# New PE filler operands (a rounded fp32 tile and a bf16 triangular tile), their set-up on Pool, and the start-up filler matmuls around the modulation rows

A Trainium2 kernel in raw Bass, reviewed for correctness before it was run.

## The reference

~~~python
import math
import jax
import jax.numpy as jnp
from jax import lax
import numpy as np
import jax, jax.numpy as jnp
D_MODEL = 1024
BATCH = 1
SEQ = 512
DEPTH = 1
N_MOD = 6
EPS = 1e-6
GM_CHUNK = 128
GM_HEAD = 128
GM_GROUPS = D_MODEL // GM_HEAD
GM_WIDTH = GM_GROUPS * GM_HEAD
SSM_INNER = 2 * D_MODEL
SSM_HEAD_DIM = 64
SSM_HEADS = SSM_INNER // SSM_HEAD_DIM
SSM_GROUPS = 8
SSM_STATE = 128
SSM_CONV = 4
SSM_CHUNK = 128
CONV_DIM = SSM_INNER + 2 * SSM_GROUPS * SSM_STATE
D_FF = 4 * D_MODEL
IN_SIZES = (GM_WIDTH, GM_WIDTH, SSM_INNER, CONV_DIM, SSM_HEADS, D_MODEL, D_MODEL)
IN_WIDTH = sum(IN_SIZES)
def _split_offsets(sizes):
    offs, acc = [], 0
    for s in sizes[:-1]:
        acc += s
        offs.append(acc)
    return offs
def rms_norm(x, w=None):
    xf = x.astype(jnp.float32)
    y = xf * lax.rsqrt(jnp.mean(jnp.square(xf), axis=-1, keepdims=True) + EPS)
    if w is not None:
        y = y * w.astype(jnp.float32)
    return y.astype(x.dtype)
def gated_group_rms_norm(y, z, w, groups):
    g = y.astype(jnp.float32) * jax.nn.silu(z.astype(jnp.float32))
    gs = g.reshape(*g.shape[:-1], groups, -1)
    gs = gs * lax.rsqrt(jnp.mean(jnp.square(gs), axis=-1, keepdims=True) + EPS)
    return (gs.reshape(g.shape) * w.astype(jnp.float32)).astype(y.dtype)
def sgu_branch(u, v, norm_w, ws, bs):
    b, s, _ = v.shape
    u = jax.nn.gelu(u)
    v = rms_norm(jax.nn.gelu(v), norm_w)
    vc = v.reshape(b, s // GM_CHUNK, GM_CHUNK, GM_GROUPS, GM_HEAD)
    causal = jnp.tril(jnp.ones((GM_CHUNK, GM_CHUNK), dtype=bool))
    ws_c = jnp.where(causal[None], ws, jnp.zeros_like(ws))
    sv = jnp.einsum('gij,bnjgd->bnigd', ws_c, vc) + bs.T[None, None, :, :, None]
    return u * sv.reshape(b, s, GM_WIDTH)
def ssd_scan(xs, dt, A, Bm, Cm):
    b, s, h, p = xs.shape
    g, n = Bm.shape[-2], Bm.shape[-1]
    hpg = h // g
    q = SSM_CHUNK
    nc = s // q
    def to_chunks(t):
        return jnp.swapaxes(t.reshape(b, nc, q, *t.shape[2:]), 0, 1)
    xdt = (xs.astype(jnp.float32) * dt[..., None]).reshape(b, s, g, hpg, p)
    a = (dt * A).reshape(b, s, g, hpg)
    causal = jnp.tril(jnp.ones((q, q), dtype=bool))
    def step(state, inp):
        x_c, a_c, B_c, C_c = inp
        cum = jnp.cumsum(a_c, axis=1)
        cum_t = jnp.moveaxis(cum, 1, -1)
        seg = cum_t[..., :, None] - cum_t[..., None, :]
        decay = jnp.exp(jnp.where(causal, seg, -jnp.inf))
        cb = jnp.einsum('bign,bjgn->bgij', C_c, B_c)
        y_intra = jnp.einsum('bgij,bghij,bjghp->bighp', cb, decay, x_c)
        y_inter = jnp.einsum('bign,bghpn->bighp', C_c, state) * jnp.exp(cum)[..., None]
        last = cum[:, -1]
        w_end = jnp.exp(last[:, None] - cum)
        new_state = state * jnp.exp(last)[..., None, None] + jnp.einsum(
            'bjgn,bjgh,bjghp->bghpn', B_c, w_end, x_c)
        return new_state, y_intra + y_inter
    state0 = jnp.zeros((b, g, hpg, p, n), jnp.float32)
    _, ys = lax.scan(step, state0, (to_chunks(xdt), to_chunks(a),
                                    to_chunks(Bm.astype(jnp.float32)),
                                    to_chunks(Cm.astype(jnp.float32))))
    return jnp.swapaxes(ys, 0, 1).reshape(b, s, h, p)
def ssd_branch(z, xbc, dt_raw, conv_w, conv_b, dt_bias, a_log, d_skip, norm_w):
    b, s, _ = xbc.shape
    xbc = lax.conv_general_dilated(
        xbc, conv_w[:, None, :], window_strides=(1,), padding=[(SSM_CONV - 1, 0)],
        dimension_numbers=('NWC', 'WIO', 'NWC'), feature_group_count=CONV_DIM) + conv_b
    xbc = jax.nn.silu(xbc)
    gn = SSM_GROUPS * SSM_STATE
    xs = xbc[..., :SSM_INNER].reshape(b, s, SSM_HEADS, SSM_HEAD_DIM)
    Bm = xbc[..., SSM_INNER:SSM_INNER + gn].reshape(b, s, SSM_GROUPS, SSM_STATE)
    Cm = xbc[..., SSM_INNER + gn:].reshape(b, s, SSM_GROUPS, SSM_STATE)
    dt = jax.nn.softplus(dt_raw.astype(jnp.float32) + dt_bias.astype(jnp.float32))
    A = -jnp.exp(a_log.astype(jnp.float32))
    y = ssd_scan(xs, dt, A, Bm, Cm)
    y = y + xs.astype(jnp.float32) * d_skip.astype(jnp.float32)[:, None]
    y = y.reshape(b, s, SSM_INNER).astype(z.dtype)
    return gated_group_rms_norm(y, z, norm_w, SSM_GROUPS)
def first_inputs(seed: int = 0) -> dict:
    key = jax.random.key(seed)
    ks = jax.random.split(key, 22)
    f = jnp.float32
    L = DEPTH
    def nrm(k, shape, fan_in):
        return jax.random.normal(k, shape, f) * (fan_in ** -0.5)
    x = jax.random.normal(ks[0], (BATCH, SEQ, D_MODEL), f)
    c = jax.random.normal(ks[1], (BATCH, D_MODEL), f)
    w_mod = 0.5 * nrm(ks[2], (L, D_MODEL, N_MOD * D_MODEL), D_MODEL)
    b_mod = 0.01 * jax.random.normal(ks[3], (L, N_MOD * D_MODEL), f)
    w_in = nrm(ks[4], (L, D_MODEL, IN_WIDTH), D_MODEL)
    gm_norm_w = 1.0 + 0.05 * jax.random.normal(ks[5], (L, GM_WIDTH), f)
    gm_ws = nrm(ks[6], (L, GM_GROUPS, GM_CHUNK, GM_CHUNK), GM_CHUNK)
    gm_bs = 1.0 + 0.1 * jax.random.normal(ks[7], (L, GM_GROUPS, GM_CHUNK), f)
    conv_w = nrm(ks[8], (L, SSM_CONV, CONV_DIM), SSM_CONV)
    conv_b = 0.01 * jax.random.normal(ks[9], (L, CONV_DIM), f)
    dt0 = jnp.exp(jax.random.uniform(ks[10], (L, SSM_HEADS), f,
                                     minval=math.log(1e-3), maxval=math.log(1e-1)))
    dt_bias = dt0 + jnp.log(-jnp.expm1(-dt0))
    a_log = jnp.log(jax.random.uniform(ks[11], (L, SSM_HEADS), f, minval=1.0, maxval=16.0))
    d_skip = 1.0 + 0.1 * jax.random.normal(ks[12], (L, SSM_HEADS), f)
    ssm_norm_w = 1.0 + 0.05 * jax.random.normal(ks[13], (L, SSM_INNER), f)
    w_branch_gm = nrm(ks[14], (L, GM_WIDTH, D_MODEL), GM_WIDTH)
    w_branch_ssm = nrm(ks[15], (L, SSM_INNER, D_MODEL), SSM_INNER)
    w_out = nrm(ks[16], (L, D_MODEL, D_MODEL), D_MODEL)
    w_ff1 = nrm(ks[17], (L, D_MODEL, D_FF), D_MODEL)
    w_ff2 = nrm(ks[18], (L, D_FF, D_MODEL), D_FF)
    final_norm_w = 1.0 + 0.05 * jax.random.normal(ks[19], (D_MODEL,), f)
    return {'x': x, 'c': c, 'w_mod': w_mod, 'b_mod': b_mod, 'w_in': w_in,
            'gm_norm_w': gm_norm_w, 'gm_ws': gm_ws, 'gm_bs': gm_bs,
            'conv_w': conv_w, 'conv_b': conv_b, 'dt_bias': dt_bias, 'a_log': a_log,
            'd_skip': d_skip, 'ssm_norm_w': ssm_norm_w, 'w_branch_gm': w_branch_gm,
            'w_branch_ssm': w_branch_ssm, 'w_out': w_out, 'w_ff1': w_ff1,
            'w_ff2': w_ff2, 'final_norm_w': final_norm_w}
def first_block(x, c, w_mod, b_mod, w_in, gm_norm_w, gm_ws, gm_bs, conv_w, conv_b,
              dt_bias, a_log, d_skip, ssm_norm_w, w_branch_gm, w_branch_ssm, w_out,
              w_ff1, w_ff2, final_norm_w):
    c_act = jax.nn.silu(c)
    offs = _split_offsets(IN_SIZES)
    for l in range(DEPTH):
        mod = (c_act @ w_mod[l] + b_mod[l])[:, None, :]
        sh1, sc1, g1, sh2, sc2, g2 = jnp.split(mod, N_MOD, axis=-1)
        h = rms_norm(x) * (1.0 + sc1) + sh1
        proj = h @ w_in[l]
        u, v, z, xbc, dt_raw, gate_a, gate_b = jnp.split(proj, offs, axis=-1)
        y_a = sgu_branch(u, v, gm_norm_w[l], gm_ws[l], gm_bs[l])
        y_b = ssd_branch(z, xbc, dt_raw, conv_w[l], conv_b[l], dt_bias[l], a_log[l],
                         d_skip[l], ssm_norm_w[l])
        mixed = (jax.nn.sigmoid(gate_a) * (y_a @ w_branch_gm[l])
                 + jax.nn.sigmoid(gate_b) * (y_b @ w_branch_ssm[l]))
        x = x + g1 * (mixed @ w_out[l])
        h2 = rms_norm(x) * (1.0 + sc2) + sh2
        x = x + g2 * (jnp.square(jax.nn.relu(h2 @ w_ff1[l])) @ w_ff2[l])
    return rms_norm(x, final_norm_w)
CHUNK = 64
D_MIX = D_MODEL
D_POOL = D_MIX // 2
POOL_WINDOWS = (2, 4, 8, 16)
N_POOL_GROUPS = len(POOL_WINDOWS)
POOL_GROUP = D_POOL // N_POOL_GROUPS
D_RWKV = D_MIX - D_POOL
RWKV_HEAD = 64
N_RWKV_HEADS = D_RWKV // RWKV_HEAD
DECAY_LORA = 64
AAA_LORA = 64
D_SHIFT = 3 * D_RWKV + DECAY_LORA + AAA_LORA
D_IN = 2 * D_POOL + D_SHIFT + D_RWKV
NORM_EPS = 1e-6
GN_EPS = 64e-5
def rmsnorm(x, gain):
    x32 = x.astype(jnp.float32)
    inv = lax.rsqrt(jnp.mean(x32 * x32, axis=-1, keepdims=True) + NORM_EPS)
    return (x32 * inv * gain.astype(jnp.float32)).astype(x.dtype)
def multi_scale_pool(u, pool_w, pool_scale):
    B, S, _ = u.shape
    u32 = u.astype(jnp.float32).reshape(B, S, N_POOL_GROUPS, POOL_GROUP)
    cs = jnp.cumsum(u32, axis=1)
    cs0 = jnp.concatenate([jnp.zeros_like(cs[:, :1]), cs], axis=1)
    pos = jnp.arange(S)
    outs = []
    for g, w in enumerate(POOL_WINDOWS):
        hi = cs[:, :, g]
        lo = jnp.concatenate([jnp.zeros((B, w - 1, POOL_GROUP), jnp.float32),
                              cs0[:, :S + 1 - w, g]], axis=1)
        cnt = jnp.minimum(pos + 1, w).astype(jnp.float32)[None, :, None]
        outs.append((hi - lo) / cnt - u32[:, :, g])
    pooled = jnp.stack(outs, axis=2)
    mixed = jnp.einsum('bsgc,gcd->bsgd', pooled, pool_w.astype(jnp.float32))
    return (mixed.reshape(B, S, D_POOL) * pool_scale.astype(jnp.float32)).astype(u.dtype)
def rwkv7_time_mix(feat, w0, w_up, a0, a_up, k_k, k_a, r_k, gn_gain, gn_bias):
    B, S, _ = feat.shape
    H, N = N_RWKV_HEADS, RWKV_HEAD
    f = feat.astype(jnp.float32)
    r = f[..., :D_RWKV]
    k = f[..., D_RWKV:2 * D_RWKV]
    v = f[..., 2 * D_RWKV:3 * D_RWKV]
    w_lr = f[..., 3 * D_RWKV:3 * D_RWKV + DECAY_LORA]
    a_lr = f[..., 3 * D_RWKV + DECAY_LORA:]
    ww = w0.astype(jnp.float32) + jnp.tanh(w_lr) @ w_up.astype(jnp.float32)
    decay = jnp.exp(-jnp.exp(-jax.nn.softplus(-ww) - 0.5))
    a = jax.nn.sigmoid(a0.astype(jnp.float32) + a_lr @ a_up.astype(jnp.float32))
    heads = lambda t: t.reshape(B, S, H, N)
    kk = heads(k * k_k.astype(jnp.float32))
    kk = kk / jnp.maximum(jnp.sqrt(jnp.sum(kk * kk, axis=-1, keepdims=True)), 1e-12)
    k = k * (1.0 + (a - 1.0) * k_a.astype(jnp.float32))
    r, k, v, decay, a = heads(r), heads(k), heads(v), heads(decay), heads(a)
    def step(state, inp):
        r_t, k_t, v_t, w_t, kk_t, a_t = inp
        sa = jnp.einsum('bhvk,bhk->bhv', state, -kk_t)
        state = (state * w_t[:, :, None, :]
                 + sa[..., None] * (kk_t * a_t)[:, :, None, :]
                 + v_t[..., None] * k_t[:, :, None, :])
        y_t = jnp.einsum('bhvk,bhk->bhv', state, r_t)
        return state, y_t
    tm = lambda t: jnp.moveaxis(t, 1, 0)
    state0 = jnp.zeros((B, H, N, N), jnp.float32)
    _, y = lax.scan(step, state0, (tm(r), tm(k), tm(v), tm(decay), tm(kk), tm(a)))
    y = jnp.moveaxis(y, 0, 1)
    mu = jnp.mean(y, axis=-1, keepdims=True)
    var = jnp.mean(jnp.square(y - mu), axis=-1, keepdims=True)
    y = (y - mu) * lax.rsqrt(var + GN_EPS)
    y = y * gn_gain.astype(jnp.float32).reshape(H, N) + gn_bias.astype(jnp.float32).reshape(H, N)
    bonus = jnp.sum(r * k * r_k.astype(jnp.float32), axis=-1, keepdims=True) * v
    return (y + bonus).reshape(B, S, D_RWKV)
def second_inputs(seed: int = 0) -> dict:
    key = jax.random.key(seed)
    ks = jax.random.split(key, 20)
    f32 = jnp.float32
    nrm = lambda k, shape, s: jax.random.normal(k, shape, f32) * s
    x = jax.random.normal(ks[0], (BATCH, SEQ, D_MODEL), f32)
    norm_gain = 1.0 + nrm(ks[1], (DEPTH, D_MODEL), 0.05)
    w_in = nrm(ks[2], (DEPTH, D_MODEL, D_IN), D_MODEL ** -0.5)
    pool_w = nrm(ks[3], (DEPTH, N_POOL_GROUPS, POOL_GROUP, POOL_GROUP), POOL_GROUP ** -0.5)
    pool_scale = 1.0 + nrm(ks[4], (DEPTH, D_POOL), 0.05)
    shift_mu = jax.random.uniform(ks[5], (DEPTH, D_SHIFT), f32, 0.0, 1.0)
    w0 = jax.random.uniform(ks[6], (DEPTH, D_RWKV), f32, -4.0, 2.0)
    w_up = nrm(ks[7], (DEPTH, DECAY_LORA, D_RWKV), 0.1)
    a0 = nrm(ks[8], (DEPTH, D_RWKV), 0.1)
    a_up = nrm(ks[9], (DEPTH, AAA_LORA, D_RWKV), 0.5 * AAA_LORA ** -0.5)
    k_k = 0.85 + nrm(ks[10], (DEPTH, D_RWKV), 0.05)
    k_a = 1.0 + nrm(ks[11], (DEPTH, D_RWKV), 0.05)
    r_k = nrm(ks[12], (DEPTH, N_RWKV_HEADS, RWKV_HEAD), 0.1)
    gn_gain = 1.0 + nrm(ks[13], (DEPTH, D_RWKV), 0.05)
    gn_bias = nrm(ks[14], (DEPTH, D_RWKV), 0.02)
    w_out = nrm(ks[15], (DEPTH, D_MIX, D_MODEL), D_MIX ** -0.5)
    final_gain = 1.0 + nrm(ks[16], (D_MODEL,), 0.05)
    return {"x": x, "norm_gain": norm_gain, "w_in": w_in, "pool_w": pool_w,
            "pool_scale": pool_scale, "shift_mu": shift_mu, "w0": w0, "w_up": w_up,
            "a0": a0, "a_up": a_up, "k_k": k_k, "k_a": k_a, "r_k": r_k,
            "gn_gain": gn_gain, "gn_bias": gn_bias, "w_out": w_out, "final_gain": final_gain}
def second_block(x, norm_gain, w_in, pool_w, pool_scale, shift_mu, w0, w_up, a0, a_up,
              k_k, k_a, r_k, gn_gain, gn_bias, w_out, final_gain):
    for l in range(DEPTH):
        h = rmsnorm(x, norm_gain[l])
        z = h @ w_in[l]
        u_a = z[..., :D_POOL]
        g_a = z[..., D_POOL:2 * D_POOL]
        sh = z[..., 2 * D_POOL:2 * D_POOL + D_SHIFT]
        g_b = z[..., 2 * D_POOL + D_SHIFT:]
        sh_prev = jnp.pad(sh, ((0, 0), (1, 0), (0, 0)))[:, :-1]
        sh = sh + shift_mu[l] * (sh_prev - sh)
        y_a = multi_scale_pool(u_a, pool_w[l], pool_scale[l])
        y_b = rwkv7_time_mix(sh, w0[l], w_up[l], a0[l], a_up[l], k_k[l], k_a[l],
                             r_k[l], gn_gain[l], gn_bias[l]).astype(x.dtype)
        y = jnp.concatenate([y_a * jax.nn.silu(g_a), y_b * jax.nn.silu(g_b)], axis=-1)
        x = x + y @ w_out[l]
    return rmsnorm(x, final_gain)
def setup_inputs(seed=0):
    out = dict(first_inputs(seed))
    for name, value in second_inputs(seed + 1).items():
        if name != "x":
            out[name + "_2"] = value
    return out
def reference(
    x, c, w_mod, b_mod, w_in, gm_norm_w, gm_ws, gm_bs, conv_w, conv_b, dt_bias, a_log, d_skip,
    ssm_norm_w, w_branch_gm, w_branch_ssm, w_out, w_ff1, w_ff2, final_norm_w, norm_gain_2,
    w_in_2, pool_w_2, pool_scale_2, shift_mu_2, w0_2, w_up_2, a0_2, a_up_2, k_k_2, k_a_2, r_k_2,
    gn_gain_2, gn_bias_2, w_out_2, final_gain_2,
):
    x = first_block(
        x, c, w_mod, b_mod, w_in, gm_norm_w, gm_ws, gm_bs, conv_w, conv_b, dt_bias, a_log,
        d_skip, ssm_norm_w, w_branch_gm, w_branch_ssm, w_out, w_ff1, w_ff2, final_norm_w,
    )
    return second_block(
        x, norm_gain_2, w_in_2, pool_w_2, pool_scale_2, shift_mu_2, w0_2, w_up_2, a0_2, a_up_2,
        k_k_2, k_a_2, r_k_2, gn_gain_2, gn_bias_2, w_out_2, final_gain_2,
    )
_drawn_inputs = setup_inputs
def setup_inputs(seed=0):
    import zlib
    import numpy as np
    out = dict(_drawn_inputs(seed))
    spreads = {}
    factors = {'b_mod': 2.683,
     'gm_norm_w': 8.0,
     'gm_bs': 3.859,
     'conv_b': 8.0,
     'd_skip': 5.315,
     'ssm_norm_w': 5.3,
     'pool_scale_2': 3.527,
     'a0_2': 3.133,
     'k_k_2': 6.323,
     'gn_gain_2': 3.035,
     'gn_bias_2': 7.32}
    for name, (base, spread) in spreads.items():
        noise = np.random.default_rng([zlib.crc32(name.encode()), seed]).standard_normal(out[name].shape)
        drawn = base * np.exp(spread * noise) if base else spread * noise
        out[name] = jnp.asarray(drawn.astype(out[name].dtype))
    for name, factor in factors.items():
        out[name] = (out[name] * factor).astype(out[name].dtype)
    return out
~~~

## The kernel before

This version passed the check below.

Parts that the change does not touch are left out, as marked.

~~~python
import math
from contextlib import ExitStack
import concourse.bass as bass
from concourse import mybir
F32 = mybir.dt.float32
F32R = mybir.dt.float32r
BF16 = mybir.dt.bfloat16
U8 = mybir.dt.uint8
ALU = mybir.AluOpType
ACTF = mybir.ActivationFunctionType
P = 128
EM05 = 0.6065306597126334
T = 512
NC = 4
D = 1024
KT = 8
DONE = object()
BLOCKS = (1, 2)
OFF = dict(u=0, v=1024, z=2048, x=4096, b=6144, c=7168, dt=8192, ga=8224, gb=9248)
OFF2 = dict(ua=0, ga=512, r=1024, k=1536, v=2048, lr=2560, gb=2688)
WINDOWS = [[("k", 0), ("r", 0), ("v", 0), ("gb", 0), ("ua", 0), ("ga", 0)],
           [("k", 1), ("r", 1), ("v", 1), ("ga", 1), ("gb", 1), ("ua", 1)],
# ... lines 23 to 26 left out
EARLY = 44
MOD_OPS = 32 * 3
ROOT = 1 + 16 + 32
def build_program(nc, A, out, blocks):
    ctx = ExitStack()
    def sb(name, shape, dt=F32, c=ctx):
        return c.enter_context(nc.sbuf_tensor(name, shape, dt))
    def sem(name):
        return ctx.enter_context(nc.semaphore(name))
    def region(kb, *tensors):
        with ExitStack() as c:
            if kb:
                sb(f"pad_{tensors[0][0]}", [P, kb * 256], F32, c)
            return [sb(*t, c=c) for t in tensors]
    XT = sb("XT", [P, KT, T])
    ident = sb("ident", [P, P])
    ones = sb("ones", [P, P])
    triu = sb("triu", [P, P])
    identb = sb("identb", [P, P], BF16)
    selc = sb("selc", [P, 2])
    dcol = sb("dcol", [P, 16])
    pcA = sb("pcA", [P, 128])
    pcB = sb("pcB", [P, 128])
    pcC = sb("pcC", [P, 64])
    modc = sb("modc", [P, 48])
    opc = sb("opc", [P, 16])
    small = sb("small", [P, 64])
    cact = sb("cact", [P, 8])
    raw = [sb(f"raw{i}", [P, KT, 128]) for i in range(3)]
    whi = [sb(f"whi{i}", [P, KT, 128], F32R) for i in range(3)]
    wlo = [sb(f"wlo{i}", [P, KT, 128], F32R) for i in range(3)]
    Hh = sb("Hh", [P, KT, T], F32R)
    Hl = sb("Hl", [P, KT, T], F32R)
    tmp = [sb(f"tmp{i}", [P, T]) for i in range(3)]
    acc = sb("acc", [P, T])
    rb = sb("rb", [P, T])
    EPS, GEPS, EPS2, warm = small[:, 0:1], small[:, 1:2], small[:, 2:3], small[:, 60:61]
    YB, = region(0, ("YB", [P, 16, T]))
    V, = region(32, ("V", [P, NC, D]))
    mbuf = region(98, *((f"mbuf{i}", [P, KT, P]) for i in range(2)))
    CF = [region(kb, *((f"cf{i}{j}", [P, T]) for j in range(6))) for i, kb in enumerate((32, 48))]
    YA, = region(48, ("YA", [P, KT, T]))
    (bsb, dts, bc, *stemps) = region(
        64, ("bsb", [P, KT, P]), ("dts", [P, 8, P]), ("bc", [P, 3, 32]),
        *((f"dec{i}", [P, T]) for i in range(2)),
        *((f"xn{i}", [P, T]) for i in range(2)),
        *((f"ch{i}", [P, T]) for i in range(2)),
        *((f"yv{i}", [P, T]) for i in range(2)),
        *((f"xdt{i}", [P, 256]) for i in range(2)),
        *((f"xw{i}", [P, 256]) for i in range(2)),
        *((f"state{i}", [P, 256]) for i in range(2)),
        *((f"xr{i}", [P, T + 3]) for i in range(2)),
        ("er", [P, T]), ("et", [P, T]), *((f"crow{i}", [P, T]) for i in range(2)))
    dec, xn, ch, yv, xdt, xw, state, xr = (stemps[2 * i:2 * i + 2] for i in range(8))
    er, et, *crow = stemps[16:20]
    erow = region(60, *((f"erow{i}", [P, T]) for i in range(2)))
    cum_rows, exp_rows = (nc.dram_tensor(name, (NC, 32 * P), F32, kind="Internal").ap() for name in ("cum_rows", "exp_rows"))
    sqb = region(82, *((f"sqb{i}", [P, T]) for i in range(8)))
    nrm = region(68, *((f"nrm{i}", [P, T]) for i in range(2)))
    yinv = region(64, *((f"yinv{i}", [P, T]) for i in range(2)))
    inv_rows = nc.dram_tensor("inv_rows", (8, T), F32, kind="Internal").ap()
    hk_rows, hv_rows, gq_rows = (nc.dram_tensor(n, (8, P), F32, kind="Internal").ap()
                                 for n in ("hk_rows", "hv_rows", "gq_rows"))
    wsT, wraw = region(74, ("wsT", [P, KT, P]), ("wraw", [P, KT, P]))
    GA, = region(82, ("GA", [P, KT, T]))
    GB, = region(32, ("GB", [P, KT, T]))
    R2h, R2l = region(48, ("R2h", [P, KT, T], F32R), ("R2l", [P, KT, T], F32R))
    YBh, YBl = region(0, ("YBh", [P, 16, T], F32R), ("YBl", [P, 16, T], F32R))
    mac = region(106, *((f"mac{i}", [P, P]) for i in range(4)))
    pr = region(64, *((f"pr{i}", [P, P]) for i in range(3)))
    xnat, xs = region(0, ("xnat", [P, NC, D]), ("xs", [P, NC, D]))
    wm = region(32, *((f"wm{i}", [P, KT, 256]) for i in range(4)))
    wm += region(73, *((f"wm{i}", [P, KT, 256]) for i in range(4, 8)))
    mrow = region(68, *((f"mrow{i}", [P, 256]) for i in range(2)))
    names2 = [("KR0", [P, 2, T]), ("KR1", [P, 2, T]), ("bt0", [P, T]), ("bt1", [P, T]),
              ("kt0", [P, T]), ("kt1", [P, T]), ("VT", [P, T]), ("Vn", [P, T]), ("Bn", [P, T]), ("Kn", [P, T]),
              ("KA", [P, 16, 64]), ("QG", [P, 2, 4, 2, 64]), ("Rp", [P, 8, 64])]
    names2 += [(n, [P, T]) for n in ("Xx", "Tt", "Ww")]
    names2 += [(f"wk{i}", [P, T]) for i in range(5)]
    names2 += [("Y", [P, KT, T]), ("YT", [P, T]), ("GQ", [P, T]), ("BO0", [P, T]), ("BO1", [P, T])]
    names2 += [("LRw", [P, T], F32R), ("LRa", [P, T], F32R), ("PW", [P, T]), ("rs", [P, T])]
    names2 += [("Pb", [P, 8, 64]), ("CS", [P, 9, 64])]
    names2 += [(n, [P, T]) for n in ("Ln", "AU", "RB", "RK")]
    names2 += [(f"pad{i}", [P, T + 16]) for i in range(3)]
    names2 += [(n, [P, P]) for n in ("ckk", "cvv", "cgq")]
    names2 += [("bd", [P, P]), ("fx0", [P, 32]), ("fx1", [P, 32]),
               ("rc", [P, 16]), ("omka", [P, 4]), ("kah", [P, 4]), ("hwa", [P, 8]), ("mt", [P, P])]
    names2 += [(f"msk{i}", [P, 128 if 0 < i < 6 else 64], U8) for i in range(9)]
    Z = {n[0]: t for n, t in zip(names2, region(0, *names2))}
    Y = Z["Y"]
    WSG, WA, WCS, WIP, WK = (Z[f"wk{i}"] for i in range(5))
    WKK, WR = acc, rb
    MX = [Z[f"msk{q}"] for q in range(6)]
    M_LO, M_SU, M_U = (Z[f"msk{q}"] for q in (6, 7, 8))
    OT, = region(0, ("OT", [P, NC, D]))
    names = [n[0] for n in names2]
    again = lambda n, *shape: region(sum(4 * math.prod(m[1][1:]) for m in names2[:names.index(n)]) // 1024,
                                     (f"y_{n}", [P, *shape], F32R))[0]
    yKR, ybt, ykt, yrs, ywk = again("KR0", 2, T), again("bt0", T), again("kt0", T), again("rs", T), again("wk2", T)
    y_parts = {m: (Hh[:, m, :], Hl[:, m, :]) for m in (2, 3, 6, 7)}
    y_parts[4], y_parts[0] = (Z["LRw"][:, :], yrs[:, :]), (yKR[:, 0, :], ybt[:, :])
    y_parts[1], y_parts[5] = (Z["LRa"][:, :], ykt[:, :]), (yKR[:, 1, :], ywk[:, :])
    PS = ctx.enter_context(nc.psum_tensor("PS", [P, 8, T], F32))
    BK = [PS[:, i, :] for i in range(8)]
    where, fill1, fill2 = {}, [], []
    vec = lambda name: A[name].rearrange("a (n p) -> (a n) p", p=P)
    vec1 = lambda name: A[name].rearrange("(n p) -> n p", p=P)
    def put(fill, tile, at, name, ap, n):
        fill.append((pr[tile][at:at + n, :], ap))
        where[name] = (tile, at)
        return at + n
    at = 0
    for name, ap, n in (("c", vec("c"), 8), ("b_mod", vec("b_mod"), 48), ("conv_b", vec("conv_b"), 32),
                        ("gm_norm_w", vec("gm_norm_w"), 8), ("ssm_norm_w", vec("ssm_norm_w"), 16),
                        ("final_norm_w", vec1("final_norm_w"), 8), ("norm_gain_2", vec("norm_gain_2"), 8)):
        at = put(fill1, 1, at, name, ap, n)
    put(fill2, 0, 0, "conv_w", A["conv_w"].rearrange("a k (n p) -> (a k n) p", p=P), 128)
    at = 0
    for name, ap, n in (("pool_scale_2", vec("pool_scale_2"), 4), ("shift_mu_2", vec("shift_mu_2"), 13),
                        ("w0_2", vec("w0_2"), 4), ("a0_2", vec("a0_2"), 4), ("k_k_2", vec("k_k_2"), 4),
                        ("k_a_2", vec("k_a_2"), 4),
# ... lines 148 to 192 left out
    LU = {}
# ... lines 194 to 203 left out
    NT = len(tiles)
# ... lines 205 to 211 left out
    N_BC, N_WS, N_W2 = N_PAR2 + 64, N_PAR2 + 80, N_PAR2 + 96
    s_const, s_par, s_par2 = sem("s_const"), sem("s_par"), sem("s_par2")
    s_x = [sem(f"s_xl{c}") for c in range(NC)]
    s_wm = [sem(f"s_wm{i}") for i in range(8)]
# ... lines 216 to 282 left out
    MODS = [(kind, m) for kind in ("u", "ga", "gb", "ba") for m in range(8)]
# ... lines 284 to 352 left out
    LAST = (6, 0, 1, 2, 3, 4, 5, 7)
# ... lines 354 to 366 left out
    pair = lambda b: PS[:, b:b + 2, 0:256].rearrange("p a (b t) -> p a b t", b=4)
    h4 = lambda ap: ap.rearrange("p (h d) -> p h d", h=4)
    DT, AA, CU, NCU, EC, WE, EL, SC = (dts[:, i, :] for i in range(8))
    FIRST = [(("cv", 2), [("cv", 0)]), (("cv", 3), [("cv", 1)]), (("z", 0), [("cv", 2)]), (("z", 1), [("cv", 3)])]
# ... lines 371 to 376 left out
    def sp_program(sp):
# ... lines 378 to 413 left out
        for i, name in enumerate(("dt_bias", "a_log", "d_skip")):
            sp.dma_start(bc[:, i, :], A[name].to_broadcast([P, 32])).then_inc(s_par2, 16)
        sp.dma_start(bsb[:, :, :], A["gm_bs"].rearrange("a g i -> a (g i)").to_broadcast([P, D])
                     .rearrange("p (g i) -> p g i", g=KT)).then_inc(s_par2, 16)
        def rows_out():
# ... lines 419 to 423 left out
        def load_rows(n):
# ... lines 425 to 427 left out
            if n >= 2:
                sp.wait_ge(s_dec, n - 1)
            sp.dma_start(crow[n % 2][:, :], cum_rows[c:c + 1, at].to_broadcast([P, T])).then_inc(s_crow[n % 2], 16)
            if c > 0:
                if e >= 2:
                    sp.wait_ge(s_ch, e - 1)
                sp.dma_start(erow[e % 2][:, :], exp_rows[c:c + 1, at].to_broadcast([P, T])).then_inc(s_erow[e % 2], 16)
        def y_rows_out():
            sp.wait_ge(s_yinv, 2)
# ... lines 437 to 440 left out
        def load_y_row(i):
            g = (i + 4) % 8
            if i >= 2:
                sp.wait_ge(s_yn, 2 * i - 2)
            sp.dma_start(yinv[i % 2][:, :], inv_rows[g:g + 1, :].to_broadcast([P, T])).then_inc(s_ysp[i % 2], 16)
        y_after = {tile0[MODS[16 + i]]: i for i in range(1, 8)}
        rows_after = {}
# ... lines 448 to 455 left out
                load_rows(0)
                load_rows(1)
            if t in rows_after:
                load_rows(rows_after[t])
            if t in y_after:
                if y_after[t] == 1:
                    y_rows_out()
                    load_y_row(0)
                load_y_row(y_after[t])
            if t == tile0[("u", 0)] + 2:
                sp.wait_ge(s_yb, 16)
                sp.dma_start(wraw[:, :, :], A["gm_ws"][0].rearrange("g i j -> i g j")).then_inc(s_par2, 16)
            if t in mod_after:
                load_mod(mod_after[t])
            if t == tile0[("lr", 0)] + 2:
                sp.wait_ge(s_relu, 1)
                sp.dma_start(Z["PW"][:, :].rearrange("p (g d) -> p g d", g=4),
                             A["pool_w_2"][0].rearrange("g c d -> c g d")).then_inc(s_par2, 16)
        for c in range(NC):
            sp.wait_ge(s_ot, c + 1 if c < 3 else 5)
            if c < 3:
                sp.wait_ge(s_od, c + 1)
            sp.dma_start(out[0, c * 128:(c + 1) * 128, :], OT[:, c, :]).then_inc(s_out, 16)
        sp.wait_ge(s_out, 16 * NC)
    def place_splits(f, steps):
        names = ([("lu", f)] if f else []) + [("lu", 0) if (f, n) == (0, "r") else (n + "2", m) for n, m in WINDOWS[f]][f == 0:]
        return {s: name for s, name in zip(steps, names) if s is not None}
    LEVELS = [1, 2, 4, 8, 16, 32]
    N_C0 = 16 + 3 + 4 + 2 + 9 + 2
    N_BD = N_C0 + 3
    N_MSK = N_BD + 6 * 6 + 3 * 3
    def pool_program(pool):
        pool.memset(ident[:, :], 0.0).then_inc(s_const, 1)
        pool.wait_ge(s_const, 1)
        pool.affine_select(out=ident[:, :], in_=ident[:, :], compare_op=ALU.not_equal, fill=1.0, base=0,
                           pattern=[[-1, P]], channel_multiplier=1).then_inc(s_const, 1)
        pool.memset(ones[:, :], 1.0).then_inc(s_const, 1)
        pool.wait_ge(s_const, 3)
        pool.affine_select(out=triu[:, :], in_=ones[:, :], compare_op=ALU.is_ge, fill=0.0, base=0,
                           pattern=[[1, P]], channel_multiplier=-1).then_inc(s_const, 1)
        pool.tensor_copy(identb[:, :], ident[:, :]).then_inc(s_const, 1)
        for i in range(2):
            pool.tensor_tensor(selc[:, i:i + 1], ident[:, 64 * i:64 * i + 1], ident[:, 64 * i + 32:64 * i + 33],
                               ALU.add).then_inc(s_const, 1)
        pool.wait_ge(s_const, 7)
        pool.tensor_tensor(selc[:, 0:1], selc[:, 0:1], selc[:, 1:2], ALU.add).then_inc(s_const, 1)
        own = 0
        pool.wait_ge(s_cact, 1)
        for q in range(32):
            w = mbuf[q % 2]
            pool.wait_ge(s_mraw[q % 2], 16 * (q // 2 + 2))
            if q == 24:
                pool.wait_ge(s_lo, B_YA + 8)
            pool.tensor_tensor(w[:, :, :], w[:, :, :], cact[:, :].unsqueeze(2).to_broadcast([P, KT, P]),
                               ALU.mult).then_inc(s_pool, 1)
            own += 1
            for n in (4, 2):
                pool.wait_ge(s_pool, own)
                pool.tensor_tensor(w[:, 0:n, :], w[:, 0:n, :], w[:, n:2 * n, :], ALU.add).then_inc(s_pool, 1)
                own += 1
            pool.wait_ge(s_pool, own)
            if q >= 4:
                pool.wait_ge(s_mtot, q - 3)
            pool.tensor_tensor(mac[q % 4][:, :], w[:, 0, :], w[:, 1, :], ALU.add).then_inc(s_mac, 1)
        pool.wait_ge(s_relu, 1)
        n2 = 0
        def m2(ins):
            nonlocal n2
            ins.then_inc(s_m2, 1)
            n2 += 1
        for i in range(16):
            m2(pool.memset(Z["rc"][:, i:i + 1], 1.0 / (i + 1)))
        for i in range(3):
            m2(pool.memset(Z[f"pad{i}"][:, 0:16], 0.0))
        for n in ("Ln", "AU", "RB", "RK"):
            m2(pool.memset(Z[n][:, :], 0.0))
        for i in range(2):
            pool.wait_ge(s_m2, n2)
            m2(pool.memset(Z[f"fx{i}"][:, 31:32], 0.0))
        pool.wait_ge(s_m2, n2)
        for i in range(8):
            m2(pool.memset(Z["rs"][:, 64 * i:64 * i + 1], 0.0))
        m2(pool.memset(c8(Z["rs"][:, :])[:, :, 1:64], 1.0))
        m2(pool.memset(Z["CS"][:, 8, :], 0.0))
        m2(pool.memset(Z["CS"][:, 0, :], 0.0))
        assert n2 == N_C0
        m2(pool.memset(Z["bd"][:, :], 0.0))
        pool.wait_ge(s_m2, n2)
        m2(pool.memset(Z["bd"][0:64, 0:64], 1.0))
        m2(pool.memset(Z["bd"][64:128, 64:128], 1.0))
        assert n2 == N_BD
        mt = Z["mt"]
        for q, n in enumerate(LEVELS):
# ... lines 549 to 561 left out
            for i in range(2):
# ... lines 563 to 566 left out
                else:
                    m2(pool.tensor_copy(
                        MX[q][hs, :].rearrange("p (j b n) -> p j b n", j=4, n=n),
                        mt[hs, hs].rearrange("p (b h n) -> p b h n", h=2, n=n)[:, :, 1, :].unsqueeze(1)
                        .to_broadcast([64, 4, 32 // n, n])))
        for m8, base, step, mult in ((M_LO, -1, -1, 1), (M_SU, -1, 1, -1), (M_U, 0, 1, -1)):
            pool.wait_ge(s_m2, n2)
# ... lines 574 to 613 left out
    def pe_program(pe):
# ... lines 615 to 625 left out
            for t in range(first, end):
                s = t % 3
                kt = tiles[t].shape[1]
                pe.wait_ge(s_whi, t + 1)
                pe.wait_ge(s_wlo, t + 1)
                for k in (order or range(kt)):
                    kk = (t - first) * KT + k
                    at_k = order.index(k) if order else kk
                    if base is not None:
                        pe.wait_ge(s_hi, base + at_k + 1)
                        pe.wait_ge(s_lo, base + at_k + 1)
                    pe.matmul(bank[:, :], whi[s][:, k, :], xh[:, kk, :], start=kk == 0, stop=False)
                    pe.matmul(bank[:, :], whi[s][:, k, :], xl[:, kk, :], start=False, stop=False)
                    last = pe.matmul(bank[:, :], wlo[s][:, k, :], xh[:, kk, :], start=False,
                                     stop=t == end - 1 and k == (order or range(kt))[-1])
                    if k == (order or range(kt))[-1]:
                        last.then_inc(s_tile, 1)
                    elif free:
                        last.then_inc(s_hfree, 1)
                    if k in at:
                        step()
            return bank
        def gemm_two(names, xh, xl, base, between={}, free=False):
            for name in names:
                pe.wait_ge(*ring[name][1:])
                pe.wait_ge(s_whi, last_tile(name))
                pe.wait_ge(s_wlo, last_tile(name))
            for k in range(KT):
                pe.wait_ge(s_hi, base + k + 1)
                for i, name in enumerate(names):
                    bank, s = ring[name][0], tile0[name] % 3
                    pe.matmul(bank[:, :], whi[s][:, k, :], xh[:, k, :], start=k == 0, stop=False)
                    if i == 0:
                        pe.wait_ge(s_lo, base + k + 1)
                    pe.matmul(bank[:, :], whi[s][:, k, :], xl[:, k, :], start=False, stop=False)
                    last = pe.matmul(bank[:, :], wlo[s][:, k, :], xh[:, k, :], start=False, stop=k == KT - 1)
                    if k == KT - 1:
                        last.then_inc(s_tile, 1)
                    elif free and i == 1:
                        last.then_inc(s_hfree, 1)
                for f, *args in between.get(k, ()):
                    f(*args)
        def keep_busy(n, bank=4):
            for _ in range(n):
                pe.matmul(h4(BK[bank][:, :]), identb[:, :], identb[:, :].unsqueeze(1).to_broadcast([P, 4, P]),
                          start=True, stop=True)
        def x_turned(c):
            pe.wait_ge(s_x[c], 16)
            for m in range(KT):
                if c == 2 and m == KT - 1:
                    pe.wait_ge(s_pc, 3)
                tr = pe.transpose(BK[m][:, c * 128:(c + 1) * 128], xnat[:, c, m * 128:(m + 1) * 128], ident[:, :])
                if c == NC - 1:
                    tr.then_inc(s_xtt, 1)
        pe.wait_ge(s_const, 5)
        keep_busy(10, 5)
        x_turned(0)
        x_turned(1)
        pe.wait_ge(s_par, 16 * 7)
        pe.transpose(BK[7][:, 384:512], pr[1][:, :], ident[:, :]).then_inc(s_pt, 1)
        x_turned(2)
        x_turned(3)
        pe.wait_ge(s_xt0, 2)
        keep_busy(2, 5)
        pe.wait_ge(s_xrs, 1)
        for c in range(NC):
            ms = pe.matmul(BK[7][:, c * 128:(c + 1) * 128], small[:, 4 + c:5 + c].to_broadcast([P, P]), ident[:, :],
                           start=True, stop=True)
        ms.then_inc(s_xsp, 1)
        keep_busy(4, 5)
        pe.wait_ge(s_cact, 1)
        pe.wait_ge(s_const, 8)
        pe.wait_ge(s_xt0, 5)
        def mod_rows(n):
            if n >= 2:
                pe.wait_ge(s_mrow, n - 1)
            pe.wait_ge(s_wm[MOD0[n]], 16)
            for k in range(KT):
                q = 32 * (k % 4)
                ms = pe.matmul(BK[3 + n % 2][q:q + 32, 0:256], cact[:, k:k + 1].to_broadcast([P, 32]), wm[MOD0[n]][:, k, :],
                               start=k < 4, stop=k >= 4)
            ms.then_inc(s_mt, 1)
        def mod_sums(n):
            pe.wait_ge(s_mrow, n + 1)
            if n >= 2 and n % 2 == 0:
                pe.wait_ge(s_modc, n)
            for j in range(2):
                ms = pe.matmul(BK[6][:, 2 * n + j:2 * n + j + 1], mrow[n % 2][:, j * 128:(j + 1) * 128], selc[:, 0:1],
                               start=True, stop=True)
            ms.then_inc(s_ms, 1)
        def part(t, *ks):
            bank = ring[(("dt", 0), ("cv", 0), ("cv", 1))[t]][0]
            pe.wait_ge(s_whi, t + 1)
            pe.wait_ge(s_wlo, t + 1)
            for k in ks:
                pe.wait_ge(s_hi, k + 1)
                pe.wait_ge(s_lo, k + 1)
                pe.matmul(bank[:, :], whi[t][:, k, :], Hh[:, k, :], start=k == 0, stop=False)
                pe.matmul(bank[:, :], whi[t][:, k, :], Hl[:, k, :], start=False, stop=False)
                last = pe.matmul(bank[:, :], wlo[t][:, k, :], Hh[:, k, :], start=False, stop=k == KT - 1)
            if k == KT - 1:
                last.then_inc(s_tile, 1)
        mod_rows(0)
        keep_busy(6, 5)
        mod_rows(1)
        keep_busy(2, 5)
        mod_sums(0)
        mod_sums(1)
        keep_busy(7, 5)
        mod_rows(2)
        pe.wait_ge(s_xt0, 8)
        keep_busy(3, 5)
        part(0, 0, 1)
        mod_rows(3)
        keep_busy(2, 5)
        mod_sums(2)
        mod_sums(3)
        keep_busy(9, 5)
        mod_rows(4)
        part(0, 2, 3)
        mod_rows(5)
        part(1, 0, 1)
        mod_sums(4)
        mod_sums(5)
        part(1, 2, 3)
        mod_rows(6)
        part(0, 4, 5)
        mod_rows(7)
        part(1, 4)
        mod_sums(6)
        mod_sums(7)
        part(1, 5)
        part(2, 0, 1, 2, 3, 4, 5)
        pe.wait_ge(s_par2, N_PAR2)
        pe.transpose(BK[3][:, :128], pr[0][:, :], ident[:, :]).then_inc(s_pt, 1)
        pe.transpose(BK[4][:, :rC], pr[2][0:rC, :], ident[0:rC, 0:rC]).then_inc(s_pt, 1)
        for t in range(3):
            part(t, 6, 7)
        def dt_steps():
            for s in range(48):
                if s == 1:
                    pe.wait_ge(s_dta, 1)
                    for c in range(NC):
                        tr = pe.transpose(dtT[:, c * 32:(c + 1) * 32], tmp[0][0:32, c * 128:(c + 1) * 128],
                                          ident[0:32, 0:32])
                    tr.then_inc(s_dtt, 1)
                if s == 19:
                    pe.wait_ge(s_modc, 8)
                    pe.wait_ge(s_hb, 8)
                    pe.wait_ge(s_dtv, 5)
                    pe.wait_ge(s_const, 4)
                    pe.matmul(BK[7][:, 0:128], triu[:, :], AA, start=True, stop=True)
                    pe.matmul(BK[7][:, 128:256], ones[:, :], AA, start=True, stop=True)
                    for c in range(NC):
                        ms = pe.matmul(BK[6][0:32, c * 128:(c + 1) * 128], AA[:, c * 32:(c + 1) * 32], triu[:, :],
                                       start=True, stop=True)
                    ms.then_inc(s_dtt, 1)
                yield
        def output(g, c):
            n = 4 * g + c
            pe.wait_ge(s_dtv, 7)
            pe.wait_ge(s_xdt, n + 1)
            pe.wait_ge(s_M, n + 1)
            if g > 0 or c > 1:
# ... lines 790 to 805 left out
        def ssd(g):
            F = CF[g % 2]
            def turned(c):
# ... lines 809 to 811 left out
                for j in range(3):
                    pe.transpose(BK[4][:, j * 128:(j + 1) * 128], F[j][:, sl], ident[:, :])
                pe.matmul(BK[4][:, 384:512], F[2][:, sl], F[3][:, sl], start=True, stop=True).then_inc(s_tr, 1)
            def state_new(c):
# ... lines 816 to 838 left out
        ALL = range(KT)
# ... lines 840 to 847 left out
        for j in range(8):
# ... lines 849 to 853 left out
            for c in range(NC):
# ... lines 855 to 858 left out
                for kk in range(2):
                    k, at = 2 * jj + kk, slice(4 * kk, 4 * kk + 4)
                    pe.matmul(h4(bank[:, :]), Hh[:, k, tok], whi[s][:, at, :], start=k == 0, stop=False)
                    pe.matmul(h4(bank[:, :]), Hl[:, k, tok], whi[s][:, at, :], start=False, stop=False)
                    ms = pe.matmul(h4(bank[:, :]), Hh[:, k, tok], wlo[s][:, at, :], start=False, stop=k == KT - 1)
                    if kk == 1 and c == NC - 1:
                        ms.then_inc(s_tile, 1)
# ... lines 866 to 873 left out
        for q in range(2):
            for j in range(4):
                tr = pe.transpose(BK[5 + q][:, j * 128:(j + 1) * 128], wraw[:, 4 * q + j, :], ident[:, :])
            tr.then_inc(s_wt, 1)
        def sgu(m):
# ... lines 879 to 925 left out
        def spread(n, at):
# ... lines 927 to 929 left out
            for c in range(NC):
                ms = pe.matmul(bank[:, c * 128:(c + 1) * 128], small[:, at + c:at + c + 1].to_broadcast([P, P]), ident[:, :],
                               start=True, stop=True)
            ms.then_inc(s_spread, 1)
        sums(0, acc, 6)
        pe.wait_ge(s_sgq, 8)
        keep_busy(2)
        sums_last(0, tmp[1], 8)
        keep_busy(3)
        spread(0, 24)
        keep_busy(6)
        for f in range(2):
            if f == 0:
# ... lines 943 to 1000 left out
        HALF = [slice(0, 64), slice(64, 128)]
        QUADS = [(par, h) for par in range(2) for h in range(2)]
        def rwkv(f):
# ... lines 1004 to 1015 left out
            def natural(src):
                for j in range(4):
                    ms = pe.transpose(BK[7][:, j * 128:(j + 1) * 128], src(j), ident[:, :])
                ms.then_inc(s_nt, 1)
            pe.wait_ge(s_rec, f + 1)
# ... lines 1021 to 1056 left out
            for j in range(4):
                for par, h in QUADS:
                    ms = pe.matmul(BK[5 + par][HALF[par ^ h], 256 + j * 64:256 + (j + 1) * 64], kr(0, par, h, j),
                                   ident[HALF[h], HALF[h]], start=True, stop=True)
            ms.then_inc(s_gr, 1)
            yield
# ... lines 1063 to 1102 left out
            for j in range(4):
# ... lines 1104 to 1106 left out
                for par, h in QUADS:
                    one = identb[HALF[par], 64 * par:64 * par + 64]
                    ms = pe.matmul(BK[3 + par][HALF[h], j * 64:(j + 1) * 64], one, one, start=False, stop=True)
            ms.then_inc(s_p, 1)
# ... lines 1111 to 1238 left out
        def turned(c, q):
            bk = BK[(0, 1, 2, 4)[c] if q == 0 else (5, 6, 7, 3)[c]]
            for j in range(4):
                m = q * 4 + j
                tr = pe.transpose(bk[:, j * 128:(j + 1) * 128], XT[:, m, c * 128:(c + 1) * 128], ident[:, :])
            tr.then_inc(s_ott if q == 0 else s_otv, 1)
        pe.wait_ge(s_xo, 13)
# ... lines 1246 to 1265 left out
    def act_program(act):
# ... lines 1267 to 1593 left out
        def rows_in(sm, n, rows, to):
            act.wait_ge(sm, ROOT * n + 17)
            for h in range(2):
                act.dma_start(to[64 * h:64 * h + 64, :].rearrange("p (c t) -> p c t", c=NC),
                              rows.rearrange("(c h) t -> h c t", h=2)[h:h + 1].to_broadcast([64, NC, P])).then_inc(sm, 16)
        def bonus_sums(f):
            act.wait_ge(s_hs, 2 * f + 2)
            act.activation(Z["cvv"][:, :], ring[("hv", f)][0][:, 0:128], ACTF.Copy).then_inc(s_hw, 1)
        L = EM05
# ... lines 1603 to 1716 left out
        def rwkv(f):
            KA, QG, Pb = (Z[n] for n in ("KA", "QG", "Pb"))
            act.wait_ge(s_q, f)
            for i in range(2):
                hs = slice(64 * i, 64 * i + 64)
                e = act.activation(c8(Z["Xx"][hs, :]), ident[hs, hs].unsqueeze(1).to_broadcast([64, 8, 64]), ACTF.Copy)
            e.then_inc(s_id, 1)
            natural(f, 0, Z["Vn"][:, :])
# ... lines 1725 to 1830 left out
    def dve_program(v):
# ... lines 1832 to 1916 left out
        c4 = lambda ap: ap.rearrange("p (c h) -> p c h", c=NC)
        bcast = lambda i: bc[:, i, :].unsqueeze(1).to_broadcast([P, NC, 32])
        def dt_steps():
            for s in range(48):
# ... lines 1921 to 1990 left out
        def gate_z(i):
            g, j = divmod(i, 2)
            F = CF[g % 2][4 + j]
# ... lines 1994 to 2014 left out
        def ssd(g):
            F = CF[g % 2]
            colh = lambda ap, c: ap[:, c * 32 + g * 4:c * 32 + g * 4 + 4].unsqueeze(2).to_broadcast([P, 4, 64])
            def inputs(c):
                n = 4 * g + c
                v.wait_ge(s_xn, n + 1)
                if n >= 2:
                    v.wait_ge(s_yi, n - 1)
                v.tensor_tensor(h4(xdt[n % 2][:, :]), h4(xn[n % 2][:, 0:256]), colh(DT, c), ALU.mult).then_inc(s_xdt, 1)
                own(v.tensor_tensor(xn[n % 2][:, 384:512], xn[n % 2][:, 384:512], triu[:, :], ALU.mult))
            def inputs_end(c):
                n = 4 * g + c
                v.wait_ge(s_dtv, 8)
                v.tensor_tensor(h4(xw[n % 2][:, :]), h4(xn[n % 2][:, 0:256]), colh(WE, c), ALU.mult).then_inc(s_xw, 1)
            def decayed(c):
                n = 4 * g + c
                d = dec[n % 2]
                v.wait_ge(s_dec, n + 1)
                v.wait_ge(s_dve, nown)
                v.tensor_tensor(h4(d[:, :]), h4(d[:, :]), xn[n % 2][:, 384:512].unsqueeze(1).to_broadcast([P, 4, P]),
                                ALU.mult).then_inc(s_M, 1)
            def receivers(c):
# ... lines 2037 to 2039 left out
                v.wait_ge(s_erow[e % 2], 16 * (e // 2 + 2))
                v.tensor_tensor(h4(ch[n % 2][:, :]), h4(erow[e % 2][:, :]),
                                F[3][:, c * 128:(c + 1) * 128].unsqueeze(1).to_broadcast([P, 4, P]),
                                ALU.mult).then_inc(s_ch, 1)
            def state_next(c):
# ... lines 2045 to 2050 left out
                else:
                    v.wait_ge(s_st, 3 * g + c)
                    own(v.tensor_tensor(h4(to[:, :]), h4(state[(c - 1) % 2][:, :]), colh(EL, c), ALU.mult))
                    v.wait_ge(s_dve, nown)
                    v.tensor_tensor(to[:, :], to[:, :], BK[5][:, 0:256], ALU.add).then_inc(s_st, 1)
# ... lines 2056 to 2103 left out
        for q in range(2):
            v.wait_ge(s_wt, q + 1)
            v.wait_ge(s_yb, 16)
            v.tensor_tensor(wsT[:, 4 * q:4 * q + 4, :], h4(BK[5 + q][:, :]),
                            triu[:, :].unsqueeze(1).to_broadcast([P, 4, P]), ALU.mult).then_inc(s_wsT, 1)
        v.wait_ge(s_vsq, 5)
        own(v.reciprocal(small[:, 16:20], small[:, 16:20]))
# ... lines 2111 to 2114 left out
        def sgu(m):
# ... lines 2116 to 2119 left out
            v.scalar_tensor_tensor(out=c3(q[:, :]), in0=c3(BK[3 + m % 2][:, :]), scalar=col("gm_norm_w", m),
                                   in1=bsb[:, m, :].unsqueeze(1).to_broadcast([P, NC, P]), op0=ALU.mult,
                                   op1=ALU.add).then_inc(s_sgq, 1)
            v.wait_ge(s_ug, m + 1)
# ... lines 2124 to 2304 left out
        def prep(f):
# ... lines 2306 to 2312 left out
            for s in range(8 * len(WINDOWS[f])):
# ... lines 2314 to 2324 left out
                if s == when["cum"]:
                    v.wait_ge(s_dve, nown)
                    v.tensor_copy(fx[:, 0:8], fy[:, :, 31]).then_inc(s_cs, 1)
                    v.wait_ge(s_cs, 3 * f + 1)
                    v.tensor_tensor(fy, fy, fx[:, 0:8].unsqueeze(2).to_broadcast([P, 8, 64]), ALU.subtract).then_inc(s_cs, 1)
                if s == when["exc"]:
                    v.wait_ge(s_cs, 3 * f + 2)
# ... lines 2332 to 2427 left out
        def masked(dst, mask, src):
            return v.copy_predicated(two(dst[:, :]), mask[:, :].unsqueeze(1).unsqueeze(1).to_broadcast([P, 2, 4, 64]), src)
        def doubled(n, mask):
            return v.copy_predicated(Z["Xx"][:, :].rearrange("p (a b h n) -> p a b h n", a=2, h=2, n=n)[:, :, :, 1, :],
                                     mask[:, :].rearrange("p (b n) -> p b n", n=n).unsqueeze(1)
                                     .to_broadcast([P, 2, 128 // n, n]),
                                     PS[:, 3:5, 0:128].rearrange("p a (b n) -> p a b n", n=n))
        def turned(n):
# ... lines 2436 to 2443 left out
        def rwkv(f):
# ... lines 2445 to 2459 left out
            v.wait_ge(s_dve, nown)
            v.scalar_tensor_tensor(out=heads, in0=small[:, 40:48].unsqueeze(2).to_broadcast([P, 8, 64]), scalar=-1.0 / 64,
                                   in1=heads, op0=ALU.mult, op1=ALU.add).then_inc(s_half, 1)
            yield
# ... lines 2464 to 2489 left out
            v.tensor_tensor(CS[:, 1:9, :].rearrange("p (j a) t -> p a j t", a=2), pair(5),
                            fx[:, 24:32].rearrange("p (j a) -> p a j", a=2).unsqueeze(3).to_broadcast([P, 2, 4, 64]),
                            ALU.mult).then_inc(s_pe, 1)
            yield
# ... lines 2494 to 2519 left out
        def norm_gain(f):
            YT = Z["YT"]
# ... lines 2522 to 2526 left out
        def norm_bias(f):
            YT = Z["YT"]
# ... lines 2529 to 2621 left out
_INS = [
# ... lines 2623 to 2627 left out
_OUTS = [((1, 512, 1024), "float32")]
def kernel(**inputs):
# ... lines 2630 to 2635 left out
    for name in _INS:
        a = _np.ascontiguousarray(inputs[name])
        arrays[f"in_{name}_dram"] = a
        args[name] = nc.dram_tensor(f"in_{name}_dram", a.shape, _mybir.dt.from_np(a.dtype), kind="ExternalInput").ap()
    outs = []
    for i, (shape, dtype) in enumerate(_OUTS):
        dt = _mybir.dt.from_np(_np.dtype(dtype))
        outs.append(nc.dram_tensor(f"out_{i}_dram", shape, dt, kind="ExternalOutput").ap())
# ... lines 2644 to 2647 left out
~~~

## The change

The change replaces some of the idle-time filler matmuls in the start-up phase so that TensorE stays active while it waits for modulation weights. Two new constant operands are built on Pool after the existing constants: `filler`, four copies of the identity in F32R, and `triub`, a bf16 copy of the triangular mask. `keep_busy_rounded` and `keep_busy_half` alternate stationary operands and `keep_busy_rounded` varies the width, so the filler resembles the real GEMMs and its length can be tuned. The results go to bank 5 and are never used.

~~~diff
--- before.py
+++ after.py
@@ -97,8 +97,10 @@
     xnat, xs = region(0, ("xnat", [P, NC, D]), ("xs", [P, NC, D]))
     wm = region(32, *((f"wm{i}", [P, KT, 256]) for i in range(4)))
     wm += region(73, *((f"wm{i}", [P, KT, 256]) for i in range(4, 8)))
     mrow = region(68, *((f"mrow{i}", [P, 256]) for i in range(2)))
+    filler, = region(108, ("filler", [P, 512], F32R))
+    triub = sb("triub", [P, P], BF16)
     names2 = [("KR0", [P, 2, T]), ("KR1", [P, 2, T]), ("bt0", [P, T]), ("bt1", [P, T]),
               ("kt0", [P, T]), ("kt1", [P, T]), ("VT", [P, T]), ("Vn", [P, T]), ("Bn", [P, T]), ("Kn", [P, T]),
               ("KA", [P, 16, 64]), ("QG", [P, 2, 4, 2, 64]), ("Rp", [P, 8, 64])]
     names2 += [(n, [P, T]) for n in ("Xx", "Tt", "Ww")]
@@ -498,8 +500,11 @@
             pool.tensor_tensor(selc[:, i:i + 1], ident[:, 64 * i:64 * i + 1], ident[:, 64 * i + 32:64 * i + 33],
                                ALU.add).then_inc(s_const, 1)
         pool.wait_ge(s_const, 7)
         pool.tensor_tensor(selc[:, 0:1], selc[:, 0:1], selc[:, 1:2], ALU.add).then_inc(s_const, 1)
+        pool.tensor_copy(triub[:, :], triu[:, :]).then_inc(s_const, 1)
+        for i in range(4):
+            pool.tensor_copy(filler[:, i * 128:(i + 1) * 128], ident[:, :]).then_inc(s_const, 1)
         own = 0
         pool.wait_ge(s_cact, 1)
         for q in range(32):
             w = mbuf[q % 2]
@@ -668,8 +673,16 @@
         def keep_busy(n, bank=4):
             for _ in range(n):
                 pe.matmul(h4(BK[bank][:, :]), identb[:, :], identb[:, :].unsqueeze(1).to_broadcast([P, 4, P]),
                           start=True, stop=True)
+        def keep_busy_rounded(n, width, bank=5):
+            for i in range(n):
+                pe.matmul(BK[bank][:, 0:width], filler[:, i % 2 * 128:i % 2 * 128 + 128], filler[:, 0:width],
+                          start=True, stop=True)
+        def keep_busy_half(n, bank=5):
+            for i in range(n):
+                pe.matmul(h4(BK[bank][:, :]), identb[:, :] if i % 2 else triub[:, :],
+                          identb[:, :].unsqueeze(1).to_broadcast([P, 4, P]), start=True, stop=True)
         def x_turned(c):
             pe.wait_ge(s_x[c], 16)
             for m in range(KT):
                 if c == 2 and m == KT - 1:
@@ -725,23 +738,26 @@
                 last = pe.matmul(bank[:, :], wlo[t][:, k, :], Hh[:, k, :], start=False, stop=k == KT - 1)
             if k == KT - 1:
                 last.then_inc(s_tile, 1)
         mod_rows(0)
-        keep_busy(6, 5)
+        pe.wait_ge(s_const, 13)
+        keep_busy_rounded(8, 256)
         mod_rows(1)
         keep_busy(2, 5)
         mod_sums(0)
         mod_sums(1)
-        keep_busy(7, 5)
+        keep_busy_half(7)
         mod_rows(2)
         pe.wait_ge(s_xt0, 8)
         keep_busy(3, 5)
         part(0, 0, 1)
         mod_rows(3)
         keep_busy(2, 5)
         mod_sums(2)
         mod_sums(3)
-        keep_busy(9, 5)
+        keep_busy_rounded(4, 256)
+        keep_busy_rounded(4, 384)
+        keep_busy_rounded(4, 128)
         mod_rows(4)
         part(0, 2, 3)
         mod_rows(5)
         part(1, 0, 1)
~~~

## The check

The check is the build for the chip, then a run in the instruction-level simulator with its race detector on. The run must end, and the outputs must be finite and agree with the reference within bounds. The ways it can end:

A. it passes
B. a data race: two accesses to the same memory (SBUF, PSUM or DRAM) that nothing orders, a PSUM bank conflict among them
C. a semaphore race: a wait that different increments can meet, or an increment or clear that is not ordered with a wait and can change what the wait sees
D. deadlock or hang: instructions wait on each other for ever, whether the build finds the cycle, the simulator stops, or the run times out
E. NaN or inf turns up in an output or on the way
F. wrong values: finite, but they differ from the reference by more than the check allows
G. a read of memory that was never written or still holds another tile's data, or an access out of bounds
H. the build refuses the kernel: no space, an operand or instruction that the hardware rules do not allow, or a check of the builder such as low-precision accumulation
I. the chip stops the program with an error

## The review, before the run

**SBUF placement (highest risk).** `region` opens its own `ExitStack`, allocates an optional pad and the tensors, and releases them on return. Every `region(0, ...)` therefore starts at the same address, just above the permanent tensors, which end with `acc` and `rb`. In the old code every permanent `sb(...)` shown comes before the first `region`.

The new `triub = sb("triub", [P, P], BF16)` uses the permanent stack, but it comes after many regions have been handed out and released. The allocator is back at the base, so `triub` gets bytes 0 to 255 of the overlay area. Earlier regions already name those bytes: `YB`, `YBh`, and `xnat` from `xnat, xs = region(0, ("xnat", [P, NC, D]), ...)`. In `xnat`, 256 bytes are 64 fp32 values, so `triub` is exactly `xnat[:, 0, 0:64]`.

Accesses to these bytes at start-up include:
- The x load writes `xnat` chunk 0 by DMA and signals `s_x[0]`.
- PE reads them in `x_turned(0)` after `pe.wait_ge(s_x[c], 16)`.
- Pool writes them in `pool.tensor_copy(triub[:, :], triu[:, :])`. Its only preceding waits are on `s_const`.
- PE reads them as `triub` in `keep_busy_half(7)`.

Pool waits on neither `s_x` nor any PE signal before this copy. The wait that PE gained, `pe.wait_ge(s_const, 13)`, comes after all four `x_turned` calls, so it cannot order the Pool write before the transposes. The early `pe.wait_ge(s_const, 5)` does not cover increment 9. Ordering the DMA after the copy would need the load's issuer to wait for `s_const` 9. The load lines are not shown, but the old constants ended at 8.

So the Pool write is unordered with the DMA write and with the PE read of chunk 0. If the DMA lands last, the data are right, but `triub` holds fp32 bit patterns read as bf16. If Pool lands last, 64 columns of x are corrupt. Either way the race detector has an unordered pair on the same bytes.

**Shift of later regions.** `names2`, `OT` and `again` are allocated after `triub`, so they move up 256 bytes relative to `R2h`, `GA`, `YBh` and the rest. `again` moves together with `names2`, so its aliases still match. `names2` ends near 104.5 KB, so space is fine. Exact alignment with earlier regions is lost, which is a smaller second hazard.

**`filler` at 108 KB.** `mac` ends at 108, `mbuf` at 106, the upper `wm` at 105, and the 64 KB group near 106.4. Nothing listed overlaps 108 to 110. Permanent tensors total about 97.6 KB, giving about 207.6 KB against roughly 208 KB usable. It is tight but fits.

**Semaphore counts.** The old `s_const` total is 8: 1 + 1 + 1 + 1 + 1 + 2 + 1. One for `triub` and four for `filler` make 13, matching the wait. Pool is the only incrementer shown, so the older waits for 4, 5 and 8 keep their meaning. `triu` and `ident` are complete before the copies, by `pool.wait_ge(s_const, 7)`. No deadlock: the copies precede `pool.wait_ge(s_cact, 1)` and depend on nothing later.

**PSUM.** Each replaced filler run already targeted bank 5 at the same place. Widths 128, 256 and 384 fit in one bank, and every filler matmul uses `start=True`. No new reader is added.

**Operands.** `filler` is written as F32R and used as F32R on both sides. `triub` and `identb` are both bf16. The column slices stay within 512.

**Numerics.** Filler results are discarded. Values change only if Pool overwrites x. NaN in bank 5 is possible when `triub` holds x bits, but the conflicting accesses happen earlier.

The place to trust least is the `triub` allocation below the regions.

Chances: A 4%, B 87%, C 1%, D 1%, E 2%, F 2%, G 1%, H 2%, I 0%.

Forecast: B.

## The result

The version failed with a data race.

~~~text
RaceCondition: Single-core race (core 0)
WRITE(triub) without proper synchronization with prior op WRITE(xnat) that updates s_xl0 to 16, but this WRITE only waited on s_xl0 >= 0. The prior op is SDMA packets on HWDGE queue of SP (qSPDynamicHW) engines 0,1,2,3,4,5,6,7,8,9,10,11,12,13,14,15 (#0 on engine 0).
Prior Instruction I-49 :  SP DMACopy out=[dt.float32@xnat_set:[[4096, 128], [1, 1024]]] in=[dt.float32@in_x_dram_set:[[1024, 128], [1, 1024]]] queue=qSPDynamicHW mode=Copy oob_is_err=True cce_op=AluOpType.bypass single_packet=False ant_dge_precooked=True  update:S[s_xl0]+=16
Current Instruction I-747 :  PL TensorCopy out=[dt.bfloat16@triub_set:[[128, 128], [1, 128]]] in=[dt.float32@triu_set:[[128, 128], [1, 128]]]  update:S[s_const]++1
~~~

## The repair

A later version passed the same check. Against the failing version:

~~~diff
--- before.py
+++ after.py
@@ -37,18 +37,19 @@
         with ExitStack() as c:
             if kb:
                 sb(f"pad_{tensors[0][0]}", [P, kb * 256], F32, c)
             return [sb(*t, c=c) for t in tensors]
     XT = sb("XT", [P, KT, T])
     ident = sb("ident", [P, P])
     ones = sb("ones", [P, P])
     triu = sb("triu", [P, P])
     identb = sb("identb", [P, P], BF16)
+    triub = sb("triub", [P, P], BF16)
     selc = sb("selc", [P, 2])
     dcol = sb("dcol", [P, 16])
     pcA = sb("pcA", [P, 128])
     pcB = sb("pcB", [P, 128])
     pcC = sb("pcC", [P, 64])
     modc = sb("modc", [P, 48])
     opc = sb("opc", [P, 16])
     small = sb("small", [P, 64])
     cact = sb("cact", [P, 8])
@@ -92,20 +93,19 @@
     GB, = region(32, ("GB", [P, KT, T]))
     R2h, R2l = region(48, ("R2h", [P, KT, T], F32R), ("R2l", [P, KT, T], F32R))
     YBh, YBl = region(0, ("YBh", [P, 16, T], F32R), ("YBl", [P, 16, T], F32R))
     mac = region(106, *((f"mac{i}", [P, P]) for i in range(4)))
     pr = region(64, *((f"pr{i}", [P, P]) for i in range(3)))
     xnat, xs = region(0, ("xnat", [P, NC, D]), ("xs", [P, NC, D]))
     wm = region(32, *((f"wm{i}", [P, KT, 256]) for i in range(4)))
     wm += region(73, *((f"wm{i}", [P, KT, 256]) for i in range(4, 8)))
     mrow = region(68, *((f"mrow{i}", [P, 256]) for i in range(2)))
-    filler, = region(108, ("filler", [P, 512], F32R))
-    triub = sb("triub", [P, P], BF16)
+    filler, = region(106, ("filler", [P, 512], F32R))
     names2 = [("KR0", [P, 2, T]), ("KR1", [P, 2, T]), ("bt0", [P, T]), ("bt1", [P, T]),
               ("kt0", [P, T]), ("kt1", [P, T]), ("VT", [P, T]), ("Vn", [P, T]), ("Bn", [P, T]), ("Kn", [P, T]),
               ("KA", [P, 16, 64]), ("QG", [P, 2, 4, 2, 64]), ("Rp", [P, 8, 64])]
     names2 += [(n, [P, T]) for n in ("Xx", "Tt", "Ww")]
     names2 += [(f"wk{i}", [P, T]) for i in range(5)]
     names2 += [("Y", [P, KT, T]), ("YT", [P, T]), ("GQ", [P, T]), ("BO0", [P, T]), ("BO1", [P, T])]
     names2 += [("LRw", [P, T], F32R), ("LRa", [P, T], F32R), ("PW", [P, T]), ("rs", [P, T])]
     names2 += [("Pb", [P, 8, 64]), ("CS", [P, 9, 64])]
     names2 += [(n, [P, T]) for n in ("Ln", "AU", "RB", "RK")]
~~~

## Which parts matter

Each of these was run through the same check:

- only the part of the repair at lines 46 to 46 (from `selc = sb("selc", [P, 2])`) of the failing version: was refused by the build ("AssertionError: ran out of SBUF while allocating tensor filler (dt.float32r[128, 512]); need 2048B, have 2016B (base=227328, top=229344) /   line 2661, in kernel: build_program(nc, args, outs[0], BLOCKS) /   line 102, in build_program: filler, = region(108, ("filler", [P, 512], F32R))")

## Why

**The fault.** `region` reserves nothing for good. It opens its own `ExitStack`, allocates an optional pad and the named tensors, and frees them on return. The next allocation then starts again just above the permanent tensors, which until this change all came before the first `region` call shown.

The change places `triub = sb("triub", [P, P], BF16)` after many regions have come and gone. It is permanent from that line on, but it receives the first bytes of the overlay area. `xnat, xs = region(0, ("xnat", [P, NC, D]), ...)` had already named those bytes. A `[P, P]` bf16 tile takes 128 × 2 = 256 bytes per partition. In fp32 `xnat` that is 64 elements, so `triub` is `xnat[:, 0, 0:64]`.

SP's DMA of the first chunk of x fills columns 0 to 1023 of chunk 0 and raises `s_xl0` by 16. Pool's `pool.tensor_copy(triub[:, :], triu[:, :])` has only `s_const` waits before it. The tool therefore says it "only waited on s_xl0 >= 0", names the DMA write to `xnat` as the prior op, and reports two unordered writes to shared bytes.

PE also reads these bytes in `x_turned(0)`. Nothing shown orders that read against the Pool copy, since `pe.wait_ge(s_const, 13)` comes after all four `x_turned` calls. The run stopped at the first pair, so this second one is not reported.

**The repair.** It declares `triub` beside `identb`, before any region, and deletes the late declaration. Every region base then lies above `triub`, so no overlay can share its bytes. This removes the overlap itself. A wait by Pool on `s_x[0]` would answer the printed pair but could still destroy x columns before they are read, unless it also waited for every reader (not run).

**The filler line.** Moving `filler` from 108 to 106 has no part in the race; it makes room. The run of the early declaration alone shows why. With every base 256 bytes higher, `filler` began at 227328 and had 229344 − 227328 = 2016 bytes for its 2048, which is 32 short. In the failing version the base was 256 bytes lower, so it fitted with 224 to spare. Starting 2 KB lower solves this.

That partial run still contained the late `triub = sb(...)`, but the build stopped at `filler` before reaching it. It shows nothing about the race. Read as code, the late line would have declared `triub` a second time, so the deletion is needed with the early declaration.

At 106 `filler` covers exactly the 2 KB of `mac0` to `mac3` and the last 0.4 KB or so of the 64 KB group. The passing run shows that these uses are ordered under the check. Which waits do so is not fully visible, because the lines that load `mbuf` are left out.

**Not settled.** No run shows whether the 256-byte shift of `names2`, `OT` and `again` in the failing version would have caused a further report. Apart from the refused build with `filler` at 108, no run tries the early `triub` with another place for `filler`.

## On a chip

It could do harm: if Pool's copy landed after the DMA and before PE's transposes, features 0 to 63 of the first 128 tokens would be replaced by mask bits and the output would be wrong. If the DMA landed last, only a filler operand whose results are discarded would be spoiled. This rests on the code and on the Trainium skill page "Trainium Architecture — The Big Picture", by which engines run independently unless a semaphore orders them; which order a chip would take is not shown.

## The review in hindsight

The review forecast B and named the exact pair that the tool printed. The deciding step was to treat `region` as an allocator that gives its space back, and then to ask where a plain `sb` call lands after it: "The allocator is back at the base, so `triub` gets bytes 0 to 255 of the overlay area." It then listed the tenants of those bytes and found that Pool's copy waits only on `s_const`. It also checked that the new `pe.wait_ge(s_const, 13)` stands too late to order the Pool copy against the transposes.

The space estimate, "tight but fits", held for this version: the later build message implies 224 bytes to spare.

The "smaller second hazard" from the shifted regions was left as a suspicion without a named pair, and no run shown confirms it.

## What to carry to other kernels

Where SBUF is overlaid by allocating and releasing, the place of a declaration in the source decides its address. A permanent tensor must come before the first overlay, or it can share bytes with overlays named earlier. When one is added there, every overlay base rises by its size, so recheck the overlay that ends nearest the top: here 256 bytes turned a fit with 224 to spare into a shortage of 32. Constants written at start-up need checking against the input loads in flight at the same time.
